# A change to a kernel

A Trainium2 kernel in Tile. Each change is traced through the code before it is run; then its result is given, and at the end why.

## The inputs

From the reference program:

~~~python
D_MODEL = 1024
BATCH = 1
SEQ = 512
DEPTH = 1
N_META = 16
BLOCK = 128
LEAD_PAD = BLOCK - N_META
SB_HEAD_DIM = 64
SB_WIDTH = D_MODEL // 2
SB_HEADS = SB_WIDTH // SB_HEAD_DIM
HG_HEAD_DIM = 128
HG_WIDTH = D_MODEL - SB_WIDTH
HG_HEADS = HG_WIDTH // HG_HEAD_DIM
MIX_WIDTH = SB_WIDTH + HG_WIDTH
IN_SPLITS = [SB_WIDTH, SB_WIDTH, SB_WIDTH, HG_WIDTH, HG_WIDTH, HG_WIDTH, HG_WIDTH]
IN_PROJ_WIDTH = sum(IN_SPLITS)
N_GROUPS = 4
EXPERTS_PER_GROUP = 8
N_EXPERTS = N_GROUPS * EXPERTS_PER_GROUP
TOP_K_IN_GROUP = 2
EXPERT_FF = D_MODEL // 2
MOE_BLOCK = 128
EPS = 1e-6
CHUNK = 64
CONV_CH = D_MODEL
CONV_K = 31
D_INNER = 2 * D_MODEL
HEAD_DIM = 64
N_HEADS = D_INNER // HEAD_DIM
N_GROUPS_2 = 8
HEADS_PER_GROUP = N_HEADS // N_GROUPS_2
D_STATE = 128
SSM_CONV_K = 4
XBC_CH = D_INNER + 2 * N_GROUPS_2 * D_STATE
FFN_HIDDEN = ((8 * D_MODEL // 3 + 255) // 256) * 256
RMS_EPS = 1e-6
LN_EPS = 1e-5
OFF_Z = 2 * CONV_CH
OFF_XBC = OFF_Z + D_INNER
OFF_DT = OFF_XBC + XBC_CH
def setup_inputs(seed=0):
    out = dict(first_inputs(seed))
    for name, value in second_inputs(seed + 1).items():
        if name != "x":
            out[name + "_2"] = value
    return out
def setup_inputs(seed=0):
    import zlib
    import numpy as np
    out = dict(_drawn_inputs(seed))
    spreads = {}
    factors = {'b_router_group': 2.891,
     'b_router_expert': 4.405,
     'gate_b_2': 8.0,
     'glu_b_2': 5.987,
     'conv_dw_b_2': 3.212,
     'conv_ln_b_2': 6.348,
     'conv_pw_b_2': 3.91,
     'ssm_conv_b_2': 2.851}
    for name, (base, spread) in spreads.items():
        noise = np.random.default_rng([zlib.crc32(name.encode()), seed]).standard_normal(out[name].shape)
        drawn = base * np.exp(spread * noise) if base else spread * noise
        out[name] = jnp.asarray(drawn.astype(out[name].dtype))
    for name, factor in factors.items():
        out[name] = (out[name] * factor).astype(out[name].dtype)
    return out
~~~

## The kernel

This version passes the check below. Parts that the changes do not touch are left out, as marked.

~~~python
from contextlib import ExitStack, contextmanager, nullcontext
import concourse.bass as bass
import concourse.tile as tile
from concourse import mybir
from concourse._compat import with_exitstack
F32 = mybir.dt.float32
F32R = mybir.dt.float32r
BF16 = mybir.dt.bfloat16
I32 = mybir.dt.int32
U8 = mybir.dt.uint8
AF = mybir.ActivationFunctionType
OP = mybir.AluOpType
AX = mybir.AxisListType
PSUM = bass.MemoryType.PSUM
DRAM = bass.MemoryType.DRAM
P = 128
D = 1024
T = 512
NT = 4
KD = 8
NMETA = 16
NE = 32
FF = 512
CAP = 64
RA = 4
NB = 8
NC = 4
def dap(t, off, ap):
    return bass.AP(tensor=t.tensor, offset=t.offset + off, ap=ap)
class Ctx:
    pass
class Tags:
    def __init__(self, **pools):
        self.pools, self.n = pools, {}
    def tile(self, shape, dtype, name, tag, bufs=None):
# ... lines 36 to 42 stand in the diff
    nc.gpsimd.iota(rel, pattern=[[1, P]], base=0, channel_multiplier=-1,
                   allow_small_or_imprecise_dtypes=True)
    g.rel = rel
    def cmp(name, op, val=0.0, scale=None, dt=F32):
        t = cp.tile([P, P], dt, name=name)
        if scale is None:
            nc.vector.tensor_scalar(t, rel, val, None, op0=op)
        else:
            nc.vector.tensor_scalar(t, rel, val, scale, op0=op, op1=OP.mult)
        return t
    g.cmp = cmp
    g.ident = cmp("ident", OP.is_equal)
    g.eps = cp.tile([P, 1], F32, name="epsc")
    nc.vector.memset(g.eps, 1e-6)
    g.epsl = cp.tile([P, 1], F32, name="epslc")
    nc.vector.memset(g.epsl, 1e-5)
def more_consts(g):
# ... lines 60 to 62 left out
    g.ones = cp.tile([P, P], F32, name="ones")
    V.memset(g.ones, 1.0)
def rows128(a, nrow, off=0):
    return dap(a, off, [[P, nrow], [1, P]])
def ring_tile(g):
# ... lines 68 to 70 left out
    if g.ringb is not None:
# ... lines 72 to 79 left out
def split(g, w, shape, pool=None):
# ... lines 81 to 84 left out
    hv = hi.rearrange("p (k n) -> p k n", k=shape[0])
    lv = lo.rearrange("p (k n) -> p k n", k=shape[0])
# ... lines 87 to 90 left out
    nc.tensor.matmul(ps, ah, bh, start=first, stop=False)
    nc.tensor.matmul(ps, ah, bl, start=False, stop=False)
    nc.tensor.matmul(ps, al, bh, start=False, stop=last)
def gemm_feat(g, ws, xh, xl, evac):
    for c in range(2 * len(ws)):
        wh, wl = split(g, ws[c // 2][:, :, (c % 2) * P:(c % 2 + 1) * P], (KD, P))
        ps = g.psum.tile([P, 512], F32, name="psg", tag="t4", bufs=5)
        for k in range(KD):
            mm3(g.nc, ps, wh[:, k], wl[:, k], xh[:, k], xl[:, k], k == 0, k == KD - 1)
        evac(c, ps)
def to_feat(g, x, gain, xh, xl, xf=None):
    nc = g.nc
    for k in range(KD):
        ps = g.psum.tile([P, 512], F32, name="pst", tag="g")
        for c in range(NT):
            nc.tensor.transpose(ps[:, c * P:(c + 1) * P], x[:, c, k * P:(k + 1) * P], g.ident)
        gk = gain[:, k:k + 1] if gain is not None else 1.0
        if xh is not None:
            nc.scalar.activation(xh[:, k], ps, AF.Copy, scale=gk)
            nc.vector.scalar_tensor_tensor(xl[:, k], ps, gk, xh[:, k], op0=OP.mult, op1=OP.subtract)
        if xf is not None:
            nc.vector.tensor_copy(xf[:, k], ps)
def norm_chunk(g, pool, src, c, rows=P):
    nc = g.nc
    junk = pool.tile([P, D], F32, name="junk", tag="junk", bufs=1)
    ss = pool.tile([P, 1], F32, name="ss", tag="ss", bufs=4)
    nc.scalar.activation(junk[:rows], src, AF.Square, accum_out=ss[:rows])
    rt = pool.tile([P, 1], F32, name="rt", tag="rt", bufs=4)
    nc.scalar.activation(rt[:rows], ss[:rows], AF.Sqrt, bias=g.eps[:rows], scale=1.0 / D)
    rs = pool.tile([P, 1], F32, name="rs", tag="rs", bufs=4)
    nc.vector.reciprocal(rs[:rows], rt[:rows])
    return rs
@contextmanager
def in_order(g):
    te, tc = g.nc.tensor, g.tc
    saved = te.matmul, te.transpose
    def wrap(f):
        return lambda *a, **k: tc.keep_in_program_order(f(*a, **k))
    try:
        te.matmul, te.transpose = wrap(saved[0]), wrap(saved[1])
        yield
    finally:
        del te.matmul, te.transpose
def gemm_krow(g, src, nk, rowlen, xget, out_feat, evac, banks, tail=0, first=0, more=None, steps=False, kx=3):
    nc = g.nc
    kc = 2
# ... lines 137 to 143 stand in the diff
    def xsplit(k, pool, bufs):
        x = xget(k)
        xh = pool.tile([P, T], F32R, name="kxh", tag="kxh", bufs=bufs)
        xl = pool.tile([P, T], F32R, name="kxl", tag="kxl", bufs=bufs)
        nc.scalar.activation(xh, x, AF.Copy)
        nc.vector.tensor_tensor(xl, x, xh, op=OP.subtract)
        return xh, xl
    def mm(i, k, xs, ws):
        (xh, xl), (wh, wl) = xs, ws
        if out_feat:
            cs = slice(i * P, (i + 1) * P)
            mm3(nc, acc[i], wh[:, cs], wl[:, cs], xh, xl, k == 0, k == nk - 1)
        else:
            c, n = i // 2, i % 2
            cs, ns = slice(c * P, (c + 1) * P), slice(n * 512, n * 512 + 512)
            mm3(nc, acc[i], xh[:, cs], xl[:, cs], wh[:, ns], wl[:, ns], k == 0, k == nk - 1)
    held = []
    order = list(range(first, nk, kc)) + list(range(0, first, kc))
    n = 0
    for k0 in order:
        kt = min(kc, nk - k0)
        w = load_w(g, src, k0 * P, kt, rowlen, 0, 1024)
        for kk in range(kt):
            k = k0 + kk
            pool = more[0] if more is not None and nk - tail <= n < nk - tail + more[1] else None
            wh, wl = split(g, w[:, kk:kk + 1, :], (1, 1024), pool)
            ws = (wh[:, 0], wl[:, 0])
            xs = xsplit(k, pool or g.kx, more[1] if pool else kx)
# ... lines 172 to 177 left out
    if steps:
        with in_order(g):
            todo = []
            for i in range(8):
                for k, xs, ws in held:
                    mm(i, k, xs, ws)
                todo = [e for e in todo if next(e, False) is None]
                e = evac(i, acc[i])
                if next(e, False) is None:
                    todo.append(e)
            while todo:
                todo = [e for e in todo[::-1] if next(e, False) is None][::-1]
        return
    for i in range(8):
        for k, xs, ws in held:
            mm(i, k, xs, ws)
        if held:
            evac(i, acc[i])
    for i in range(8 if not held else 0):
        evac(i, acc[i])
def gemm_tok4(g, ws, xh, xl, evac):
    ps = [g.psum.tile([P, 512], F32, name="pst4", tag="t4", bufs=5) for _ in range(NT)]
    for i in range(KD // 2):
        wh, wl = split(g, ws[i // 2][:, 2 * (i % 2):2 * (i % 2) + 2, :], (2, 512))
        for c in range(NT):
            cs = slice(c * P, (c + 1) * P)
            for kk in range(2):
                k = 2 * i + kk
                mm3(g.nc, ps[c], xh[:, k, cs], xl[:, k, cs], wh[:, kk], wl[:, kk], k == 0, k == KD - 1)
    for c in range(NT):
        evac(c, ps[c])
def phase1(g, I, dbg):
    nc, tc = g.nc, g.tc
    V = nc.vector
    x_ap = I["x"]
    w_in = I["w_in"]
    WROW = 3584
    hpool = g.hst.enter_context(tc.tile_pool(name="hres", bufs=1, side="right"))
    x = hpool.tile([P, NT, D], F32, name="x")
    k_st = ExitStack()
    mixp = g.hst.enter_context(tc.tile_pool(name="mixp", bufs=1, side="right"))
    g.mixp = mixp
    mix = mixp.tile([P, 8, T], F32, name="mix", tag="mix")
    kp = k_st.enter_context(tc.tile_pool(name="p1k", bufs=1, side="right"))
    sbo = k_st.enter_context(tc.tile_pool(name="sbo", bufs=1, side="right"))
    xt_st = ExitStack()
    pa = xt_st.enter_context(tc.tile_pool(name="p1", bufs=1, side="right"))
# ... lines 225 to 231 stand in the diff
    xl = pa.tile([P, KD, T], F32R, name="xl")
    xmT = pa.tile([P, KD, 32], F32, name="xmT")
    g.split = xt_st.enter_context(tc.tile_pool(name="split", bufs=2, side="right"))
    pt = xt_st.enter_context(tc.tile_pool(name="ptmp", bufs=1, side="right"))
    lb_st = ExitStack()
    lbp = lb_st.enter_context(tc.tile_pool(name="lbp", bufs=1, side="right"))
    lb = lbp.tile([P, 512], F32, name="lb")
    lb1 = lbp.tile([P, 512], F32, name="lb1")
    pn_st = ExitStack()
    pn = pn_st.enter_context(tc.tile_pool(name="p1n", bufs=1, side="right"))
    raw = pn.tile([P, P], F32, name="vec1_raw")
    V.memset(raw, 0.0)
    o_gmix, o_sb, o_hg, g.o_gffn = 0, 8, 12, 16
    raw0 = pn.tile([KD, P], F32, name="raw0")
    nc.scalar.dma_start(raw0, rows128(I["g_mix"], KD))
    wf = []
    for c in range(NT):
        nc.sync.dma_start(x[:, c], dap(x_ap, c * P * D, [[D, P], [1, D]]))
        if c % 2:
            wf.append(load_w(g, w_in, c // 2 * 4 * P, 4, WROW, 2048, 512))
    for o, (name, n) in ((0, ("g_mix", 8)), (8, ("sb_gain", 4)), (12, ("hg_gain", 4)), (16, ("g_ffn", 8))):
        nc.sync.dma_start(raw[o:o + n, :], rows128(I[name], n))
    rt0 = pn.tile([P, 1], F32, name="rt0")
    nc.scalar.activation(rt0, g.eps, AF.Sqrt)
    gm = pn.tile([P, D], F32, name="gm")
    for n in range(2):
        ps = g.psum.tile([P, 4, P], F32, name="pgn", tag="g")
        for k in range(4):
            r = o_gmix + 4 * n + k
            nc.tensor.matmul(ps[:, k], g.ident[:KD, r:r + 1].to_broadcast([KD, P]), raw0, start=True, stop=True)
        V.tensor_copy(gm[:, 512 * n:512 * n + 512], ps.rearrange("p k j -> p (k j)"))
    for c in range(NT):
        rs = norm_chunk(g, pn, x[:, c], c)
        xn = pn.tile([P, D], F32, name="xn", bufs=2)
        V.scalar_tensor_tensor(xn, x[:, c], rs, gm, op0=OP.mult, op1=OP.mult)
        for i in range(2):
            ps = g.psum.tile([P, 4, P], F32, name="pst", tag="t4", bufs=5)
# ... lines 269 to 275 left out
    def w_cols(c0):
        return [load_w(g, w_in, 0, KD, WROW, c0 + 256 * r, 256) for r in range(2)]
    vec = g.const.tile([P, P], F32, name="vec1")
    g.vec1 = vec
    ps = g.psum.tile([P, 512], F32, name="psv", tag="g")
    nc.tensor.transpose(ps[:, :P], raw, g.ident)
    V.tensor_copy(vec, ps[:, :P])
    xm = pn.tile([NMETA, D], F32, name="xm")
    nc.sync.dma_start(xm, I["meta_tokens"])
    lg = pn.tile([P, 2, 512], F32, name="lg")
    nc.sync.dma_start(lg, dap(I["lb_logits"], 0, [[0, P], [512, 2], [1, 512]]))
# ... lines 287 to 289 left out
    ps = g.psum.tile([P, 512], F32, name="pst", tag="g")
    for k in range(KD):
        nc.tensor.transpose(ps[:, k * NMETA:(k + 1) * NMETA], xm[:, k * P:(k + 1) * P], g.ident[:NMETA, :NMETA])
    V.tensor_copy(xmT[:, :, :NMETA], ps[:, :KD * NMETA].rearrange("p (k m) -> p k m", k=KD))
# ... lines 294 to 304 left out
    def ctile(name, dt=F32, shape=(P, P)):
        return kp.tile(list(shape), dt, name=name)
# ... lines 307 to 350 left out
    V.tensor_copy(mu, m)
    masks[0] = mu
    zb = kp.tile([1, P], BF16, name="zb")
    V.memset(zb, 0.0)
    pn_st.close()
    def meta_tok(ws):
        ps = g.psum.tile([P, 512], F32, name="psm", tag="t4", bufs=5)
        for r in range(2):
            for i in range(4):
                nc.tensor.matmul(ps[32 * i:32 * i + 32, :], xmT[:, 4 * r + i, :], ws[r][:, i],
                                 start=(r == 0), stop=(r == 1), tile_position=(0, 32 * i))
        s = pt.tile([P, 512], F32, name="mpart", tag="pt")
        V.tensor_copy(s, ps)
        ps = g.psum.tile([P, 512], F32, name="psm", tag="t4", bufs=5)
        nc.tensor.matmul(ps, r4, s, start=True, stop=True)
        return ps
    logf = hgo.tile([P, NT, 512], F32, name="logf")
# ... lines 368 to 374 stand in the diff
    vt = xf[:, :2048].rearrange("p (c n) -> p c n", c=NT)
    kT = xf[:, 2048:].rearrange("p (c n) -> p c n", c=4)
    def f_evac(c, ps, rows=P):
        lf = logf[:, c] if rows == P else lfm
        kk = kin[:, c] if rows == P else kim
        nc.scalar.activation(lf, ps[:rows], AF.Sigmoid)
        nc.scalar.activation(kk, ps[:rows], AF.Sigmoid, scale=-1.0)
        V.tensor_mul(lf, lf, lb1[:rows])
        V.tensor_add(lf, lf, lb[:rows])
        V.tensor_mul(kk, kk, lb1[:rows])
    def silu_to(i):
        def evac(c, ps):
            s = pt.tile([P, 512], F32, name="sig", tag="pt")
            nc.scalar.activation(s, ps, AF.Sigmoid)
            V.tensor_mul(mix[:, i + c], ps, s)
        return evac
    gemm_tok4(g, wf, xh, xl, f_evac)
# ... lines 392 to 395 left out
    hw_ = xt_st.enter_context(tc.tile_pool(name="hgw", bufs=1, side="right"))
    def ht(tag, shape=(P, 512), bufs=1, dt=F32):
        return hw_.tile(list(shape), dt, name=tag, tag=tag, bufs=bufs)
    def head_norm(ps, sq, ones, scale, gain, idx):
        nc.scalar.activation(sq, ps, AF.Square)
        pm = g.psum.tile([P, 512], F32, name="psn", tag="g")
        nc.tensor.matmul(pm, ones, sq, start=True, stop=True)
        nc.scalar.activation(sq, pm, AF.Ln, bias=g.eps, scale=scale)
        nc.scalar.activation(sq, sq, AF.Exp, scale=-0.5)
        V.scalar_tensor_tensor(mix[:, idx], ps, gain, sq, op0=OP.mult, op1=OP.mult)
    def hg_heads(hh):
        H = []
        for h in hh:
            q = Ctx()
            q.hs, q.hq = slice(h * P, (h + 1) * P), mix[:, 4 + h]
            ps = g.psum.tile([P, 512], F32, name="psb", tag="g")
# ... lines 412 to 415 left out
            ps = g.psum.tile([P, 512], F32, name="psk", tag="g")
# ... lines 417 to 428 left out
        def level(q, b, lh, rh):
            pl = g.psum.tile([P, NT, P], F32, name="psl", tag="g")
# ... lines 431 to 457 left out
            nc.scalar.activation(U, dif, AF.Exp, scale=-1.0)
            nc.scalar.activation(dif, dif, AF.Exp)
            nc.gpsimd.tensor_tensor(U, U, q.kt, op=OP.mult)
            V.tensor_tensor(dif, dif, q.hq, op=OP.mult)
            level(q, 0, U, dif)
        for h, q in zip(hh, H):
            ps = g.psum.tile([P, 3, P], F32, name="pss", tag="g")
            for c in range(3):
                nc.tensor.matmul(ps[:, c], trisl, logf[:, c, q.hs], start=True, stop=True)
            kd = ht("kd", (P, 3, P))
            nc.scalar.activation(kd, ps, AF.Exp)
            nc.gpsimd.tensor_tensor(kd, kd, kin[:, :3, q.hs], op=OP.mult)
            pv = g.psum.tile([P, NT, P], F32, name="pkv", tag="g")
            nc.tensor.matmul(pv[:, 3, :], kim[:, q.hs], ihm[:, q.hs], start=True, stop=True)
            for c in range(3):
                nc.tensor.matmul(pv[:, c, :], kd[:, c], ih[:, c, q.hs], start=True, stop=True)
            S = ht("S", (P, NT, P))
# ... lines 475 to 481 stand in the diff
                nc.tensor.matmul(o[:, cs], S[:, c], q.qb[:, cs], start=False, stop=True)
            head_norm(o, ht("sq"), g.ones, 1.0 / P, vec[:, o_hg + h:o_hg + h + 1], 4 + h)
            nc.gpsimd.tensor_tensor(mix[:, 4 + h], mix[:, 4 + h], mix[:, h], op=OP.mult)
    def v_proj():
        w = w_rows(1024)
        gemm_tok4(g, w, xh, xl, lambda c, ps: V.tensor_copy(vt[:, c], ps))
        V.tensor_copy(vm, meta_tok(w))
    def k_proj():
        w = w_cols(512)
        gemm_feat(g, w, xh, xl, lambda c, ps: V.tensor_copy(kT[:, c], ps))
        ps = g.psum.tile([P, 4, 32], F32, name="psm", tag="t4", bufs=5)
        for c in range(4):
            for k in range(KD):
                nc.tensor.matmul(ps[:, c], w[c // 2][:, k, (c % 2) * P:(c % 2 + 1) * P], xmT[:, k],
                                 start=(k == 0), stop=(k == KD - 1))
        V.tensor_copy(kmT, ps)
    def q_proj():
        gemm_feat(g, w_cols(0), xh, xl, lambda c, ps: nc.scalar.activation(qT[:, c], ps, AF.Copy, scale=0.125))
    def softplus(z, out, tmp):
        nc.scalar.activation(tmp, z, AF.Abs)
        nc.scalar.activation(tmp, tmp, AF.Exp, scale=-1.0)
        nc.scalar.activation(tmp, tmp, AF.Ln, bias=1.0)
        V.scalar_tensor_tensor(out, z, 0.0, tmp, op0=OP.max, op1=OP.add)
    def sb_pair(hp):
        run = runs = None
        def parts(name, x, n):
            if n < 256:
                return (x,)
            pool = sp_ if name == "s" else sq_
            hi = pool.tile([P, 2, 512], F32R, name=name + "h", bufs=2)
            lo = pool.tile([P, 2, 512], F32R, name=name + "l", bufs=2)
            V.tensor_copy(hi[:, :, :n], x[:, :, :n])
            (V if name == "s" else nc.gpsimd).tensor_tensor(lo[:, :, :n], x[:, :, :n], hi[:, :, :n], op=OP.subtract)
            return hi, lo
        def minus(zz, name, xs, a, n, last):
            ms = {("tri", 1): ntri, ("tri", 2): ntr, ("ones", 1): nones, ("ones", 2): nor}
# ... lines 518 to 527 stand in the diff
                                 skip_group_check=True)
            if j == 3:
                nc.tensor.matmul(o, zb, zb[:, 0:1].to_broadcast([1, 512]), start=True, stop=False, skip_group_check=True)
            tmp = sp_.tile([P, 2, 512], F32, name="sbt", tag="sbt", bufs=2)
            spt = sp_.tile([P, 2, 512], F32, name="spt", tag="spt", bufs=4)
            softplus(z[:, :, :N], spt[:, :, :N], tmp[:, :, :N])
            dg = spt[:, :, :P]
            nc.gpsimd.affine_select(out=dg, in_=dg, pattern=[[0, 2], [1, P]], compare_op=OP.is_gt,
                                    fill=0.0, base=0, channel_multiplier=-1)
            sums = parts("s", spt, N)
            for a in range(2):
                minus(z[:, a, :N], "tri", sums, a, N, run is None)
                if run is not None:
                    minus(z[:, a, P:N], "ones", runs, a, N - P, True)
            wt = sq_.tile([P, 2, 512], F32, name="wt", tag="wt", bufs=2)
            nc.scalar.activation(wt[:, :, :N], z[:, :, :N], AF.Exp)
            dg = wt[:, :, :P]
            nc.gpsimd.affine_select(out=dg, in_=dg, pattern=[[0, 2], [1, P]], compare_op=OP.is_gt,
                                    fill=0.0, base=0, channel_multiplier=-1)
            if run is not None:
                nc.gpsimd.tensor_tensor(spt[:, :, P:N], spt[:, :, P:N], run[:, :, :N - P], op=OP.add)
            run, runs = spt, (sums if run is None else parts("r", spt, N))
            for a in range(2):
                h = 2 * hp + a
                nc.tensor.matmul(o[64 * a:64 * a + 64, P * j:], vt[:, j, 64 * h:64 * h + 64], wt[:, a, :N],
                                 start=False, stop=False, skip_group_check=True, tile_position=(0, 64 * a))
        zm = g.psum.tile([P, 512], F32, name="zm", tag="g")
        for a in range(2):
            nc.tensor.matmul(zm[32 * a:32 * a + 32, :], kmT[64 * a:64 * a + 64, hp, :],
                             qT[64 * a:64 * a + 64, hp, :], start=True, stop=False, skip_group_check=True,
                             tile_position=(64 * a, 32 * a))
        tmp, spm, wm = (sq_.tile([P, 512], F32, name=n) for n in ("mt", "spm", "wm"))
        softplus(zm[:64], spm[:64], tmp[:64])
        nc.tensor.matmul(zm[:64], ntri32[:64, :64], spm[:64], start=False, stop=False, skip_group_check=True)
        for a in range(2):
            for i, r in enumerate(runs):
# ... lines 564 to 566 left out
        for a in range(2):
            h = 2 * hp + a
            nc.tensor.matmul(o[64 * a:64 * a + 64, :], vm[32 * a:32 * a + 32, 64 * h:64 * h + 64],
                             wm[32 * a:32 * a + 32, :], start=False, stop=True, skip_group_check=True,
                             tile_position=(32 * a, 64 * a))
        head_norm(o, sq_.tile([P, 512], F32, name="sq", bufs=2) if hp < 3 else kT[:, 3], b64, 1.0 / 64,
                  vec[:, o_sb + hp:o_sb + hp + 1], hp)
    pre = nc.scalar.preload_act_table_set("natural_log_exp_and_others")
    tc.keep_in_program_order(pre)
    with tc.issue_after(pre.ins):
# ... lines 577 to 581 left out
        ps = g.psum.tile([P, 512], F32, name="pss", tag="g")
# ... lines 583 to 585 left out
        hg_heads((0, 1))
        k_proj()
        hg_heads((2, 3))
        q_proj()
        v_proj()
        xt_st.close()
        pst_st.close()
        a_st, b_st = ExitStack(), ExitStack()
        sp_ = b_st.enter_context(tc.tile_pool(name="sb", bufs=1, side="right"))
        ntr, nor = (sp_.tile([P, P], F32R, name=n) for n in ("ntr", "nor"))
        V.tensor_copy(ntr, ntri)
        V.tensor_copy(nor, nones)
        nom = sp_.tile([P, 96], F32R, name="nom")
        V.tensor_scalar(nom, nones[:, :96], 0.0, None, op0=OP.mult)
        V.tensor_copy(nom[:, 32:64], nones[:, :32])
        sq_ = b_st.enter_context(tc.tile_pool(name="sb2", bufs=1, side="right"))
        psz = a_st.enter_context(tc.tile_pool(name="ps1z", bufs=1, space=PSUM))
# ... lines 603 to 610 stand in the diff
            sb_pair(hp)
            if hp == 0:
                p3_params(g, g.psum)
        b_st.close()
        k_st.close()
    if dbg is not None and "o_sbT" in dbg:
        for i in range(4):
            nc.sync.dma_start(dbg["o_sbT"][i * P:(i + 1) * P, :], mix[:, i])
            nc.sync.dma_start(dbg["o_hgT"][i * P:(i + 1) * P, :], mix[:, 4 + i])
    h = x
    g.rb = ExitStack()
    ringb = g.rb.enter_context(tc.tile_pool(name="ringb", bufs=NB))
    g.rp = g.rb.enter_context(tc.tile_pool(name="route", bufs=1))
    rt = route_tiles(g)
    mn_st = g.mn_st = ExitStack()
    mnp = mn_st.enter_context(tc.tile_pool(name="mnp", bufs=1))
# ... lines 627 to 639 stand in the diff
    def evac(i, ps):
        got["ps", i] = ps
        if i == 0:
            loads()
        if i >= 6:
            yield from chunk(i // 2, (i % 2,), (ps,))
        elif i % 2:
            yield from chunk(i // 2, (0, 1), (got["ps", i - 1], ps))
    def chunk(c, ns, banks):
        if 0 in ns:
            got["ss"] = g.kx.tile([P, 4], F32, name="ss", tag="ss", bufs=4)
            got["pl"] = banks[0]
        ss, bank = got["ss"], got["pl"]
        pl = bank[:, :36]
        hT = {}
        for n, ps in zip(ns, banks):
            hv = h[:, c, 512 * n:512 * n + 512]
            V.tensor_add(hv, hv, ps)
        yield
        for n, ps in zip(ns, banks):
            for k in range(4):
# ... lines 661 to 669 stand in the diff
            V.tensor_add(ss[:, 2:3], ss[:, 0:1], ss[:, 1:2])
            nc.scalar.activation(ss[:, 3:4], ss[:, 2:3], AF.Ln, bias=g.eps, scale=1.0 / D)
            nc.scalar.activation(rs, ss[:, 3:4], AF.Exp, scale=-0.5)
        yield
        for n in ns:
            for k in range(4):
                nc.tensor.matmul(pl, hT[n][:, k], g.wr[:, 4 * n + k], start=(n + k == 0), stop=(n == 1 and k == 3))
        if 1 not in ns:
            return
        if 1 in ns:
            V.scalar_tensor_tensor(g.L[:, c], pl, rs, g.br, op0=OP.mult, op1=OP.add)
            if g.mnh is None:
                g.mnh = mixp.tile([P, NT, D], F32R, name="mnh", tag="mix")
            mnh = g.mnh
# ... lines 684 to 690 stand in the diff
        if c == 0:
            yield
            yield
            yield
            places(g, rt, 0, bank)
# ... lines 696 to 702 stand in the diff
            first_rows(d)
    def first_rows(c):
        for k in range(KD):
            ks = slice(k * P, (k + 1) * P)
            px = got["pz"][k // 4][:, k // 2 % 2, k % 2]
            nc.tensor.matmul(px, g.mnh[:, c, ks], rt.oh[c], start=(c == 0 and k % 2 == 0), stop=False,
# ... lines 709 to 715 stand in the diff
    w_st.close()
    g.a_st, g.rt = a_st, rt
    g.wi, g.ringb = 0, ringb
    if dbg is not None and "h1" in dbg:
        for c in range(NT):
            nc.sync.dma_start(dbg["h1"][c * P:(c + 1) * P, :], h[:, c])
    return h
def route_consts(g, I):
    nc, V = g.nc, g.nc.vector
    mc = g.const
    def iota_row(name, n, base=0, step=1):
        t = mc.tile([P, n], F32, name=name)
        nc.gpsimd.iota(t, pattern=[[step, n]], base=base, channel_multiplier=0, allow_small_or_imprecise_dtypes=True)
        return t
    g.ios = iota_row("ios", 2 * P)
    g.io32 = iota_row("io32", 32)
    g.io4 = g.io32[:, 0:4]
# ... lines 733 to 743 left out
    nc.scalar.dma_start(g.br[:, 0:4], dap(I["b_router_group"], 0, [[0, P], [1, 4]]))
    nc.scalar.dma_start(g.br[:, 4:36], dap(I["b_router_expert"], 0, [[0, P], [1, 32]]))
    g.gcol = g.vec1[:, g.o_gffn:g.o_gffn + KD]
def route_tiles(g):
    rp, rt = g.rp, Ctx()
    def small(name, *shape):
        return rp.tile([P] + list(shape), F32, name=name)
# ... lines 751 to 757 left out
    rt.oh = [None] * NT
    return rt
def slots(g, rt, d, cs):
    V = g.nc.vector
    for c in cs:
        at = rt.srel[:, :, c, d] if d else rt.far[:, :, c]
        rt.oh[c] = g.rp.tile([P, 2 * P], F32R, name=f"oh{c}", tag=f"oh{c}")
        t = g.rp.tile([P, 2 * P], F32, name="ot_", tag=f"ot{c % 2}")
        V.tensor_scalar(t, g.ios, at[:, 0:1], None, op0=OP.is_equal)
        V.scalar_tensor_tensor(rt.oh[c], g.ios, at[:, 1:2], t, op0=OP.is_equal, op1=OP.add)
def choose(g, rt, c):
# ... lines 769 to 771 left out
    vk = g.kx.tile([P, 2, NE], F32, name="vk", tag="vk", bufs=4)
    k4 = g.kx.tile([P, 4], F32, name="k4", tag="k4", bufs=4)
# ... lines 774 to 788 left out
def places(g, rt, c, bank):
# ... lines 790 to 794 left out
    posj = g.kx.tile([P, 2, NE], F32, name="posj", tag="vk", bufs=4)
    V.tensor_tensor(posj, rt.O[:, :, c], pr[:, None, :].to_broadcast([P, 2, NE]), op=OP.mult)
    V.tensor_reduce(rt.pos[:, :, c], posj, axis=AX.X, op=OP.add)
    ok = g.kx.tile([P, 2], F32, name="ok", tag="k4", bufs=4)
# ... lines 799 to 814 left out
def moe(g, I, h, dbg):
# ... lines 816 to 818 left out
    g.ringc = st.enter_context(tc.tile_pool(name="ringc", bufs=NC, side="right"))
    def pieces():
        for p in range(NE // 2):
            for src in ("w_expert_gate", "w_expert_up"):
                for r in range(2):
                    for e in (2 * p, 2 * p + 1):
                        yield (I[src], r * 4 * P, 4, FF, 0, FF, e * D * FF)
            for n in range(2):
                for e in (2 * p, 2 * p + 1):
                    yield (I["w_expert_down"], 0, 4, D, 512 * n, 512, e * D * FF)
# ... lines 829 to 843 left out
    wk = wk_st.enter_context(tc.tile_pool(name="moew", bufs=1, side="right"))
# ... lines 845 to 847 left out
    for k in range(KD):
        px = g.pz[k // 4][:, k // 2 % 2, k % 2]
# ... lines 850 to 872 left out
    pp = ps2.enter_context(tc.tile_pool(name="ps2", bufs=1, space=PSUM))
    cnt = nc.values_load(rt.cmaxi[0:1, 0:1], min_val=0, max_val=T)
    with tc.If(cnt > CAP):
# ... lines 876 to 888 left out
        with tc.For_i(0, NE, 1) as e:
# ... lines 890 to 892 left out
            wsrc = [I[n][0, bass.ds(e, 1)].rearrange("o (k p) n -> p (o k) n", p=P)
                    for n in ("w_expert_gate", "w_expert_up", "w_expert_down")]
            for f in range(4):
                fs = slice(f * P, (f + 1) * P)
                w1 = wk.tile([P, KD, P], F32, name="ow1", tag="yh")
                w2 = wk.tile([P, KD, P], F32, name="ow2", tag="yl")
                w3 = wk.tile([P, D], F32, name="ow3", tag="og_")
# ... lines 900 to 927 left out
        ps = pp.tile([P, 512], F32, name="pc", tag="c", bufs=2)
# ... lines 929 to 933 left out
        ps = pp.tile([P, 512], F32, name="pl", tag=tag[0], bufs=tag[1])
        nc.tensor.matmul(ps, g.ident, h[:, c, 512 * n:512 * n + 512], start=True, stop=False)
        return ps
    def sums(c, n, ps, ohT, yh, yl):
# ... lines 938 to 941 left out
        nc.gpsimd.tensor_tensor(hp[:, c, ns], tt[:, c, ns], gpr[:, ns], op=OP.mult)
# ... lines 943 to 952 left out
    def gain_rows(name, i, tag):
        o = p3.offs[name][i]
        t = wk.tile([P, D], F32, name="gr", tag=tag)
# ... lines 956 to 974 left out
    def gather():
        xg = [wk.tile([P, 4, 2 * P], F32, name="xg", tag=f"xg{i}") for i in range(2)]
        for kk in range(4):
            px = pp.tile([P, 2, 2 * P], F32, name="px", tag="g", bufs=2)
            for k in range(2):
                ks = slice((2 * kk + k) * P, (2 * kk + k + 1) * P)
                for c in range(NT):
                    nc.tensor.matmul(px[:, k, :], mnh[:, c, ks], rt.oh[c], start=(c == 0), stop=False)
                    nc.tensor.matmul(px[:, k, :], mnl[:, c, ks], rt.oh[c], start=False, stop=(c == NT - 1))
# ... lines 984 to 987 left out
    p3.x2d = g.dram.tile([T, D], F32, name="x2d")
    p3.r1 = g.const.tile([P, NT], F32, name="r1")
    units = []
    for p in range(NE // 2):
# ... lines 992 to 994 left out
        if p % 2 == 0:
            og2 = onehots(p // 2)
            xg = gather() if p else xg0
            if p == NE // 2 - 2:
                mn_st.close()
                hp = tt_st.enter_context(tc.tile_pool(name="hpp", bufs=1, side="right")).tile(
                    [P, NT, D], F32, name="hp")
                tt = g.mixp.tile([P, NT, D], F32, name="tt", tag="mix")
# ... lines 1003 to 1014 left out
        for j in range(2):
            ps = pp.tile([P, FF], F32, name=f"pgu{j}", tag=f"gu{j}")
            for k in range(KD):
                for i in range(2):
                    nc.tensor.matmul(ps[64 * i:64 * i + 64], xg[k // 4][:, k % 4, q0 + 64 * i:q0 + 64 * i + 64],
                                     ws[4 * j + 2 * (k // 4) + i][:, k % 4],
                                     start=(k == 0), stop=(k == KD - 1), tile_position=(0, 64 * i))
# ... lines 1022 to 1036 left out
        yh = wk.tile([P, D], F32R, name="yh")
        yl = wk.tile([P, D], F32R, name="yl")
        for n in range(2):
# ... lines 1040 to 1045 left out
            ps = pp.tile([P, 512], F32, name="py", tag="y", bufs=2)
# ... lines 1047 to 1054 left out
            if last and n == 0:
                for c in range(NT):
                    mm = sums(c, n, rows[c], ohT, yh, yl)
# ... lines 1058 to 1062 left out
    p3.cp = p3.st.enter_context(tc.tile_pool(name="p3c", bufs=1))
# ... lines 1064 to 1066 left out
    xh = p3.xh = xpool.tile([P, KD, T], F32R, name="xh3")
    xl = p3.xl = xpool.tile([P, KD, T], F32R, name="xl3")
    r1s = []
    for c in range(NT):
        sums(c, 1, rows[c], ohT, yh, yl)
        sm = wk.tile([P, 4], F32, name="fsm", bufs=4)
        V.tensor_add(sm[:, 0:2], fs[:, c, 0], fs[:, c, 1])
        V.tensor_scalar(sm[:, 2:3], sm[:, 0:1], 1e-6 / D, 1e-12, op0=OP.mult, op1=OP.add)
        V.scalar_tensor_tensor(sm[:, 2:3], sm[:, 1:2], 1.0 / D, sm[:, 2:3], op0=OP.mult, op1=OP.add)
# ... lines 1076 to 1080 left out
        for i in range(2):
            ps = pp.tile([P, 4, P], F32, name="pst", tag=("g", "y")[i], bufs=2)
            for k in range(4):
                nc.tensor.matmul(ps[:, k], hp[:, c, (4 * i + k) * P:(4 * i + k + 1) * P], dg, start=True, stop=True)
# ... lines 1085 to 1088 left out
    for c in range(NT):
        sm, rr = r1s[c]
        nc.scalar.activation(rr[:, 1:2], sm[:, 0:1], AF.Sqrt, bias=g.eps, scale=1.0 / D)
# ... lines 1092 to 1101 left out
def p3_loads(g, I, pool):
# ... lines 1103 to 1105 left out
    for name, items in (
# ... lines 1107 to 1112 left out
        n = sum(r for _, r in items)
# ... lines 1114 to 1116 left out
        for a, r in items:
            nc.sync.dma_start(raw[r0:r0 + r, :], rows128(I[a], r, off=124 * P if name == "tdw1" else 0))
# ... lines 1119 to 1122 left out
    for a in range(2):
        nc.sync.dma_start(q.dsk[64 * a:64 * a + 64, :], dap(I["d_skip_2"], a, [[0, 64], [2, 16]]))
    q.dtb = g.const.tile([NH, 2], F32, name="dtb")
    nc.sync.dma_start(q.dtb[:, 0:1], dap(I["dt_bias_2"], 0, [[1, NH], [1, 1]]))
    nc.sync.dma_start(q.dtb[:, 1:2], dap(I["a_log_2"], 0, [[1, NH], [1, 1]]))
# ... lines 1128 to 1130 left out
        ps = pp.tile([P, 512], F32, name="psv", tag="g")
# ... lines 1132 to 1143 left out
def phase3(g, I, h, out, dbg):
# ... lines 1145 to 1148 left out
    w2 = I["w_in_2"]
# ... lines 1150 to 1154 left out
    g.psum = pp = ps_st.enter_context(tc.tile_pool(name="ps3", bufs=2, space=PSUM))
# ... lines 1156 to 1158 left out
    o_gb, o_fpre, _ = q.offs["tg"]
# ... lines 1160 to 1164 left out
    def load_cols(src, rowlen, cols):
        w = ring_tile(g)
        n = sum(c for _, c in cols)
        v = w[:, :KD * n].rearrange("p (k n) -> p k n", k=KD)
        o = 0
        for c0, cn in cols:
            nc.sync.dma_start(v[:, :, o:o + cn], dap(src, c0, [[rowlen, P], [P * rowlen, KD], [1, cn]]))
            o += cn
        return v
    def proj(w, c, tag="g", m=P):
        hi = g.split.tile([P, 1024], F32R, name="hi", tag="hi")
        lo = g.split.tile([P, 1024], F32R, name="lo", tag="lo")
        wh = hi[:, :KD * m].rearrange("p (k n) -> p k n", k=KD)
        wl = lo[:, :KD * m].rearrange("p (k n) -> p k n", k=KD)
# ... lines 1179 to 1181 left out
        ps = pp.tile([P, 512], F32, name="psg", tag=tag)
        for k in range(KD):
            mm3(nc, ps[:m], wh[:, k], wl[:, k], xh[:, k], xl[:, k], k == 0, k == KD - 1)
# ... lines 1185 to 1189 left out
    lnp = ln_st.enter_context(tc.tile_pool(name="lnp", bufs=1, side="right"))
    gw_st = ExitStack()
    wk = gw_st.enter_context(tc.tile_pool(name="gw", bufs=2, side="right"))
# ... lines 1193 to 1243 left out
    def conv(ct, vp):
        acc = cv[:, ct]
        V.tensor_scalar(acc, vp[:, 0:T], dww(0, ct), tb[:, o_dwb + ct:o_dwb + ct + 1], op0=OP.mult, op1=OP.add)
        for k in range(1, 31):
            V.scalar_tensor_tensor(acc, vp[:, k:k + T], dww(k, ct), acc, op0=OP.mult, op1=OP.add)
    def group(gi):
# ... lines 1250 to 1260 left out
        for j in range(4):
# ... lines 1262 to 1266 left out
            acc = wk.tile([P, T], F32, name="xacc", tag="t0")
            V.tensor_scalar(acc, xp[:, 0:T], tsc[:, ct:ct + 1], tb[:, o_scb + ct:o_scb + ct + 1],
                            op0=OP.mult, op1=OP.add)
            for k in range(1, 4):
                V.scalar_tensor_tensor(acc, xp[:, k:k + T], tsc[:, 32 * k + ct:32 * k + ct + 1], acc,
                                       op0=OP.mult, op1=OP.add)
            th = wk.tile([P, T], F32, name="xth", tag="t1")
            nc.scalar.activation(th, acc, AF.Tanh, scale=0.5)
            uo = wk.tile([P, T], F32, name=f"u{j}")
            V.scalar_tensor_tensor(uo, th, 1.0, acc, op0=OP.add, op1=OP.mult)
# ... lines 1277 to 1287 left out
        px = [pp.tile([P, 2, 256], F32, name="px3", tag="tr")[:, i] for _ in range(2) for i in range(2)]
# ... lines 1289 to 1307 left out
        S = wk.tile([P, 3, 256], F32, name="S3", bufs=1)
# ... lines 1309 to 1356 left out
        nc.tensor.matmul(pm, g.ones, sq[:, 0], start=True, stop=True)
# ... lines 1358 to 1374 left out
    nc.tensor.matmul(pm, g.ones, s1, start=True, stop=True)
    s2 = lnp.tile([P, T], F32, name="lns2", tag="s")
    for k in range(8):
        V.scalar_tensor_tensor(cv[:, k], pm, -1.0 / D, cv[:, k], op0=OP.mult, op1=OP.add)
# ... lines 1379 to 1383 left out
    nc.tensor.matmul(pm, g.ones, s2, start=True, stop=True)
    rs = lnp.tile([P, T], F32, name="lnr", tag="s")
    nc.scalar.activation(rs, pm, AF.Ln, bias=g.epsl, scale=1.0 / D)
# ... lines 1387 to 1405 left out
    hp2 = h_st.enter_context(tc.tile_pool(name="hres2", bufs=1, side="right"))
    h = hp2.tile([P, NT, D], F32, name="h3")
    m_st = ExitStack()
    kp_ = m_st.enter_context(tc.tile_pool(name="kx", bufs=2, side="right"))
    g.kx = kp_
    mix = kp_.tile([P, 8, T], F32, name="mix", bufs=1)
    kt_st = ExitStack()
    ktp = kt_st.enter_context(tc.tile_pool(name="kt", bufs=2, side="right"))
# ... lines 1414 to 1422 left out
    def so_evac(i, ps):
        if dbg is not None and "ssm" in dbg:
# ... lines 1425 to 1427 left out
        V.scalar_tensor_tensor(mix[:, i], gts[8 + i], 1.0, ps, op0=OP.add, op1=OP.mult)
    def pw_evac(i, ps):
        t = ktp.tile([P, T], F32, name="pwt", tag="pwt")
        nc.scalar.activation(t, ps, AF.Identity, scale=0.5, bias=tb[:, o_pwb + i:o_pwb + i + 1])
        if dbg is not None and "conv" in dbg:
            nc.sync.dma_start(dbg["conv"][i * P:(i + 1) * P, :], t)
        V.scalar_tensor_tensor(t, gts[i], 1.0, t, op0=OP.add, op1=OP.mult)
        V.tensor_add(mix[:, i], mix[:, i], t)
# ... lines 1436 to 1447 left out
    gemm_krow(g, I["ssm_out_w_2"], 16, D, so_get, True, so_evac, B3, tail=2)
    gemm_krow(g, I["conv_pw_w_2"], 8, D, lambda k: cv[:, k], True, pw_evac, B3, tail=2)
# ... lines 1450 to 1452 left out
    more = mk_st.enter_context(tc.tile_pool(name="mk", bufs=2, side="right"))
    np_st = ExitStack()
    np_ = np_st.enter_context(tc.tile_pool(name="nrm4", bufs=1))
    gp = bcast_row(np_, "gpost", I["mix_post_g_2"], D)
    gf = bcast_row(np_, "gfpre", I["ffn_pre_g_2"], D)
    def rms(pool, ss, scale):
        rt = pool.tile([P, 2], F32, name="rt2", tag="rt2", bufs=4)
        V.tensor_add(rt[:, 0:1], ss[:, 0:1], ss[:, 1:2])
        nc.scalar.activation(rt[:, 1:2], rt[:, 0:1], AF.Sqrt, bias=g.eps, scale=1.0 / D)
# ... lines 1462 to 1466 left out
    def add_normed(pool, gain, i, ps, scale, done):
        c, n = i // 2, i % 2
        ns = slice(512 * n, 512 * n + 512)
        if n == 0:
            got["ss"] = pool.tile([P, 2], F32, name="ss2", tag="ss2", bufs=4)
            got["t"] = pool.tile([P, D], F32, name="nt", tag="nt", bufs=3)
        ss, t = got["ss"], got["t"]
        junk = pool.tile([P, 512], F32, name="junk", tag="junk", bufs=1)
        nc.scalar.activation(junk, ps, AF.Square, scale=scale, accum_out=ss[:, n:n + 1])
        V.tensor_tensor(t[:, ns], ps, gain[:, ns], op=OP.mult)
        got[n] = ps
# ... lines 1478 to 1483 left out
    got = {}
    def mo_done(c, n):
        ns = slice(512 * n, 512 * n + 512)
        if n == 0:
            got["s4"] = np_.tile([P, 2], F32, name="ss4", tag="ss4", bufs=4)
            got["hg"] = np_.tile([P, D], F32, name="hg", tag="nt", bufs=3)
        s4, hg = got["s4"], got["hg"]
        junk = np_.tile([P, 512], F32, name="junk", tag="junk", bufs=1)
        nc.scalar.activation(junk, h[:, c, ns], AF.Square, accum_out=s4[:, n:n + 1])
# ... lines 1493 to 1498 left out
        for i in range(2):
            ps = got[i].rearrange("p (k t) -> p k t", k=4)
# ... lines 1501 to 1505 left out
        if dbg is not None and "xmid" in dbg:
            nc.sync.dma_start(dbg["xmid"][c * P:(c + 1) * P, :], h[:, c])
    gemm_krow(g, I["w_out_2"], 8, D, lambda k: mix[:, k], False,
# ... lines 1509 to 1513 left out
    fp = f_st.enter_context(tc.tile_pool(name="ffn", bufs=1, side="right"))
    act = fp.tile([P, HID // P, T], F32, name="act")
    for f in range(HID // P):
        w = load_cols(I["w_gate_up_2"], 2 * HID, [(128 * f, 128), (HID + 128 * f, 128)])
# ... lines 1518 to 1521 left out
    fo = f_st.enter_context(tc.tile_pool(name="fo", bufs=1, side="right"))
    g.kx = f_st.enter_context(tc.tile_pool(name="kx2", bufs=2, side="right"))
    gp2 = bcast_row(fo, "gpost2", I["ffn_post_g_2"], D)
    def fo_done(c, n):
        ns = slice(512 * n, 512 * n + 512)
        nc.sync.dma_start(dap(out, c * P * D + 512 * n, [[D, P], [1, 512]]), h[:, c, ns])
    gemm_krow(g, I["w_down_2"], HID // P, D, lambda k: act[:, k], False,
# ... lines 1529 to 1536 left out
def tile_kernel(ctx: ExitStack, tc: tile.TileContext, I, out, dbg=None, upto=9):
# ... lines 1538 to 1543 left out
    g.dram = ctx.enter_context(tc.tile_pool(name="dram", bufs=1, space=DRAM))
# ... lines 1545 to 1549 left out
    h = phase1(g, I, dbg)
    moe(g, I, h, dbg)
    if upto >= 3:
        phase3(g, I, h, out, dbg)
# ... lines 1554 to 1556 left out
_INS = ['x', 'meta_tokens', 'lb_logits', 'g_mix', 'w_in', 'sb_gain', 'hg_gain', 'w_out', 'g_ffn',
# ... lines 1558 to 1564 left out
def kernel(**inputs):
# ... lines 1566 to 1572 left out
    for name in _INS:
        a = _np.ascontiguousarray(inputs[name])
        arrays[f"in_{name}_dram"] = a
        args[name] = nc.dram_tensor(f"in_{name}_dram", a.shape, _mybir.dt.from_np(a.dtype),
                                    kind="ExternalInput").ap()
    outs = []
    for i, (shape, dtype) in enumerate(_OUTS):
        dt = _mybir.dt.from_np(_np.dtype(dtype))
        outs.append(nc.dram_tensor(f"out_{i}_dram", shape, dt, kind="ExternalOutput").ap())
# ... lines 1582 to 1585 left out
~~~

## The check

Each version is built for the chip and then run in the instruction-level simulator with its race detector on. The run must end, and the outputs must be finite and agree with the reference within bounds. A version can fail by a data race, a semaphore race, a deadlock, NaN or inf, wrong values, a read of memory that it has not written, or a refusal by the build. The simulator fills memory that was never written with NaN and refuses most reads of bytes that still belong to an earlier tile. Tile gives a tile its slot at its first write; tiles of one tag take their slots in the order in which the code first writes them, while other ready work may be reordered; a deadlock over slots is found when the kernel is built.

## Change 1, to the kernel above

~~~diff
--- before.py
+++ after.py
@@ -36,7 +36,7 @@
         ps = self.pools[tag]
         i = self.n[tag] = self.n.get(tag, -1) + 1
         p = ps[i % len(ps)]
-        return p.tile(shape, dtype, name=name, tag=tag, bufs=bufs or ps.count(p))
+        return p.tile(shape, dtype, name=name, tag=tag, bufs=ps.count(p) if len(ps) > 1 else bufs)
 def make_consts(g):
     nc, cp = g.nc, g.const
     rel = cp.tile([P, P], F32, name="rel")
@@ -137,7 +137,7 @@
     acc = []
     for tag in banks:
         if tag[0] == "2":
-            t = g.psum.tile([P, 2, 512], F32, name="acc" + tag, tag=tag[1:], bufs=g.psum_z if tag == "2z" else 3)
+            t = g.psum.tile([P, 2, 512], F32, name="acc" + tag, tag=tag[1:], bufs=3)
             acc += [t[:, 0], t[:, 1]]
         else:
             acc.append(g.psum.tile([P, 512], F32, name="acc" + tag, tag=tag))
@@ -225,7 +225,7 @@
     ps_st = ExitStack()
     psg = ps_st.enter_context(tc.tile_pool(name="ps1g", bufs=2, space=PSUM, side="right"))
     pst_st = ExitStack()
-    g.psum = Tags(g=[psg, psg], ho=[psg], t4=[pst_st.enter_context(tc.tile_pool(name="ps1", bufs=1, space=PSUM))])
+    g.psum = Tags(g=[psg], ho=[psg], t4=[pst_st.enter_context(tc.tile_pool(name="ps1", bufs=1, space=PSUM))])
     hg_st = ExitStack()
     hgo = hg_st.enter_context(tc.tile_pool(name="hgo", bufs=1))
     xh = pa.tile([P, KD, T], F32R, name="xh")
@@ -368,7 +368,7 @@
     kin = hgo.tile([P, NT, 512], F32, name="kin")
     ih = hgo.tile([P, NT, 512], F32, name="ih")
     lfm, kim, ihm = (hgo.tile([NMETA, 512], F32, name=n) for n in ("lfm", "kim", "ihm"))
-    vm = sbo.tile([P, 512], F32, name="vm")
+    vm = kp.tile([P, 512], F32, name="vm")
     qT = sbo.tile([P, 4, T], F32, name="qT")
     kmT = sbo.tile([P, 4, 32], F32, name="kmT")
     xf = x.rearrange("p c d -> p (c d)")
@@ -475,7 +475,7 @@
             V.tensor_copy(S[:, 0], pv[:, 3])
             for c in range(3):
                 V.scalar_tensor_tensor(S[:, c + 1], S[:, c], q.eb[:, c:c + 1], pv[:, c], op0=OP.mult, op1=OP.add)
-            o = g.psum.tile([P, 512], F32, name="oh", tag="ho")
+            o = g.psum.tile([P, 512], F32, name="oh", tag="ho", bufs=1)
             for c in range(NT):
                 cs = slice(c * P, (c + 1) * P)
                 nc.tensor.matmul(o[:, cs], ih[:, c, q.hs], q.sc[:, c], start=True, stop=False)
@@ -518,10 +518,10 @@
             for i, x in enumerate(xs):
                 nc.tensor.matmul(zz, ms[name, len(xs)], x[:, a, :n], start=False,
                                  stop=(last and i == len(xs) - 1), skip_group_check=True)
-        o = g.psum.tile([P, 512], F32, name="o", tag="o")
+        o = g.psum.tile([P, 512], F32, name="o", tag="o", bufs=1)
         for j in (3, 2, 1, 0):
             N = T - P * j
-            z = g.psum.tile([P, 2, 512], F32, name="z", tag="z")
+            z = g.psum.tile([P, 2, 512], F32, name="z", tag="z", bufs=3)
             for a in range(2):
                 nc.tensor.matmul(z[:, a, :N], kT[64 * a:64 * a + 64, hp, P * j:P * j + P],
                                  qT[64 * a:64 * a + 64, hp, P * j:], start=True, stop=False,
@@ -603,8 +603,7 @@
         ps_st.close()
         hg_st.close()
         pso = a_st.enter_context(tc.tile_pool(name="ps1o", bufs=1, space=PSUM, side="right"))
-        g.psum = Tags(z=[psz, psz], g=[psz, pso], o=[pso, pso])
-        g.psum_z = None
+        g.psum = Tags(z=[psz, psz, pso], g=[psz], o=[pso])
         route_consts(g, I)
         p3_loads(g, I, kp)
         for hp in range(4):
@@ -627,13 +626,15 @@
     mnl = g.mnl = mnp.tile([P, NT, D], F32R, name="mnl")
     g.mnh = None
     w_st = ExitStack()
+    late = w_st.enter_context(tc.tile_pool(name="late", bufs=1, side="right"))
+    wr = late.tile([P, KD, 36], F32, name="wr")
     g.split = w_st.enter_context(tc.tile_pool(name="split1", bufs=4, side="right"))
     g.kx = w_st.enter_context(tc.tile_pool(name="kx0", bufs=1, side="right"))
     got = {}
     def loads():
         for c in range(NT):
             nc.scalar.dma_start(x[:, c], dap(x_ap, c * P * D, [[D, P], [1, D]]))
-        g.wr = g.kx.tile([P, KD, 36], F32, name="wr")
+        g.wr = wr
         nc.scalar.dma_start(g.wr[:, :, 0:4], dap(I["w_router_group"], 0, [[4, P], [4 * P, KD], [1, 4]]))
         nc.scalar.dma_start(g.wr[:, :, 4:36], dap(I["w_router_expert"], 0, [[32, P], [32 * P, KD], [1, 32]]))
         V.tensor_tensor(g.wr, g.wr, g.gcol[:, :, None].to_broadcast([P, KD, 36]), op=OP.mult)
@@ -661,9 +662,9 @@
                 kk = 4 * n + k
                 nc.tensor.transpose(ps[:, k * P:(k + 1) * P], h[:, c, kk * P:(kk + 1) * P], g.ident)
         for n, ps in zip(ns, banks):
-            hT[n] = g.kx.tile([P, 4, P], F32, name="hT", bufs=3)
+            hT[n] = late.tile([P, 4, P], F32, name="hT", bufs=3)
             V.tensor_copy(hT[n], ps.rearrange("p (k t) -> p k t", k=4))
-            junk = g.kx.tile([P, 512], BF16, name="junk")
+            junk = late.tile([P, 512], BF16, name="junk")
             nc.scalar.activation(junk, h[:, c, 512 * n:512 * n + 512], AF.Square, accum_out=ss[:, n:n + 1])
         if 1 in ns:
             rs = g.rsn[:, c:c + 1]
@@ -684,7 +685,7 @@
             nc.scalar.activation(mnh[:, c], h[:, c], AF.Copy, scale=rs)
             for n in range(2):
                 v = slice(512 * n, 512 * n + 512)
-                t = g.kx.tile([P, 512], F32, name="mnt")
+                t = late.tile([P, 512], F32, name="mnt")
                 nc.scalar.activation(t, h[:, c, v], AF.Copy, scale=rs)
                 nc.gpsimd.tensor_tensor(mnl[:, c, v], t, mnh[:, c, v], op=OP.subtract)
         choose(g, rt, c)
@@ -696,7 +697,7 @@
         got[c] = bank
         if c < NT - 1:
             return
-        got["pz"] = [g.psum.tile([P, 2, 2, 2 * P], F32, name="pz", tag="z") for _ in range(2)]
+        got["pz"] = [g.psum.tile([P, 2, 2, 2 * P], F32, name="pz", tag="z", bufs=3) for _ in range(2)]
         for d in range(NT):
             if d < NT - 1:
                 places(g, rt, d + 1, got[d + 1])
@@ -709,7 +710,7 @@
                              skip_group_check=True)
             nc.tensor.matmul(px, mnl[:, c, ks], rt.oh[c], start=False, stop=(c == NT - 1 and k % 2 == 1),
                              skip_group_check=True)
-    gemm_krow(g, I["w_out"], KD, D, lambda k: mix[:, k], False, evac, ("2z", "2z", "g", "g", "o", "o"),
+    gemm_krow(g, I["w_out"], KD, D, lambda k: mix[:, k], False, evac, ("2z", "2z", "2z", "g", "o"),
               tail=3, first=4, steps=True, kx=4)
     fullest(g, rt, got["pl"])
     g.pz = got["pz"]
~~~

### Trace

1. The diff, hunk by hunk.
 - `Tags.tile`: the slot count becomes `ps.count(p)` for lists longer than one, else the caller's `bufs`, possibly None.
 - `gemm_krow`: "2..." banks pass `bufs=3`; `g.psum_z` goes.
 - Phase 1 `Tags`: `g=[psg]` instead of `[psg, psg]`.
 - `vm` moves from `sbo` to `kp` (2048 B per partition).
 - "ho", "o" and `z` get explicit `bufs` of 1, 1, 3.
 - Attention `Tags`: `z=[psz, psz, pso], g=[psz], o=[pso]`.
 - A new pool `late` takes `wr`, `hT`, `junk`, `mnt` from `kx0`.
 - "pz" passes `bufs=3`.
 - The `w_out` banks become three "2z", one "g", one "o".

2. Does the first PSUM period still fit 8 banks? Before: "g" had `count` 2 in `psg`, "ho" 1, t4 5. After: "g" has one pool in its list and passes None, so `psg`'s `bufs=2` holds; "ho" passes 1; every printed t4 call passes 5. The sum is 2+1+5 = 8 again. None as `bufs` falling back to the pool's count is the ordinary default of an omitted argument.

3. Attention period. A `z` tile is [P, 2, 512] F32, 4096 B, two 2 KiB banks. `psz` holds two z (4 banks) and one "g", 5 in all. `pso` holds one z (2 banks) and one "o", 3 in all. That makes 8. `psz` is opened while `psg` still holds 3 banks on the right: 5+3 = 8. `pso` opens after `ps_st.close()` and takes those 3. The old split was also 5 and 3. The `bufs=3` argument for z is ignored because its list has three entries, so neither pool asks for three z slots.

4. Rotation of z. `Tags.n` starts at -1 in the new object, so the first tile is i=0. Pairs hp 0..3 make four each, i=0..15. In pair 0: i=0 psz, 1 psz, 2 pso, 3 psz. The GEMM takes i=16 (16%3=1, psz), 17 (2, pso), 18 (0, psz): call them A, B, C. They occupy all three slots, as required for eight live accumulators: A is acc 0,1; B is acc 2,3; C is acc 4,5; "g" is acc 6; "o" is acc 7.

5. Can one "g" slot deadlock attention? Per pair, `zm` is written, read by `softplus` and later turned into `wm`; only then comes the matmul of `wm` into `o`, which feeds `head_norm`. The `pm` tile in `head_norm` is first written from `sq`, which reads the finished `o`. So the last reader of `zm` precedes `pm` by data. `pm` is read by the Ln, then the next `zm` follows. `p3_params` takes "psv" from the same tag between pairs 0 and 1; its evacuation lines are left out. Nothing printed holds two "g" tiles open.

6. Can one "o" slot deadlock? The next pair's `o` is first written by the `zb` matmul at `j == 3`. The preceding `o` is released by the `V.scalar_tensor_tensor(mix[:, idx], ps, ...)` of its `head_norm`, whose inputs (`sq`, `pm`) come from work earlier in code and need no tile of the next pair. The next pair's z may run ahead, but the earlier pair's four z tiles come first within that tag. The `spt` (4), `wt` (2) and `sh`/`sl` (2) rings likewise serve the earlier pair first. The wait is a cost only.

7. Entry to the GEMM. Acc 7 now waits for the `o` of hp=3, and acc 6 for its `pm`. Does hp=3's tail need anything the GEMM holds? Its matmuls read `kT`, `qT`, `vm`, `wm`, all attention tiles. The GEMM's early k values are 4..7 through `first=4`; they queue behind, without a back edge.

8. Now the sharp place: `got["pz"]` asks for two z tiles while routing still reads the accumulators. They are i=19 (psz) and i=20 (pso). The banks kept are `got[c]`: chunk 0 acc 0 (A), chunk 1 acc 2 (B), chunk 2 acc 4 (C), chunk 3 acc 6 ("g").
 - pz[0] needs A or C. Chunk 0 calls `places(g, rt, 0, bank)` after three extra yields: made at i=1, second step at i=2, `choose` at i=3, then i=4, 5, and `places` at i=6. So A is finished before chunk 3 ends. By strict rotation, the psz sequence numbers are A = 10+1 = 11, C = 12, pz[0] = 13: A's slot in either reading.
 - pz[1] must have B. At d=0 the code runs `places(g, rt, 1, got[1])`, B's last use, and only then `first_rows(0)`, whose k=4..7 first write pz[1]. The matmuls are held in program order by `in_order`, and that order agrees.
 - `places(2)` uses C and `places(3)` uses acc 6, after pz begins; neither slot is taken by pz.

 No cycle forms.

9. `fullest(g, rt, got["pl"])`: "pl" was last set in chunk 3's `0 in ns` step, acc 6, still alive. Chunk 3 spans acc 6 ("g", psz) and acc 7 ("o", pso), separate one-bank tiles; its `pl` lies in acc 6 alone.

10. Zero regions. The Trainium skill's page on PSUM says `first_mm` clears the bits of the whole bank in the written quadrants. `px = pz[k // 4][:, k // 2 % 2, k % 2]` puts two k values in one bank, and the start flag is on even k at c=0 only; the odd k then finds clear bits and overwrites. The move of pz[1] to `pso` changes the address, not the pairing.

11. `late`. It precedes `split1` and `kx0` on the right, inside `w_st`. The bytes moved are wr 8*36*4 = 1152, hT 3*2048, junk 1024, mnt 2048; all leave `kx0`, so the sum stays. `wr` is named before its slot exists but first written by the DMAs in `loads()`, at evac 0, then scaled by V, then read by the `pl` matmuls. `hT` keeps 3 slots; `junk` and `mnt` keep 1. `late` overlays the closed `kp` region; Tile orders the new writes after the old accessors.

12. `vm` in `kp`: written in `v_proj`, while `kp` is open (closed by `k_st` after pair 3), read at partitions 32a in `sb_pair`. `kp` grows and `sbo` shrinks by the same 2048 B, under the same stack.

13. Removal of `g.psum_z`: the "2z" accumulators go through `Tags`, which ignores 3. `B3` for phase 3 is left out; "2..." entries other than "2z" had 3 already.

14. Weighing. The riskiest new access is pz[1] taking B's only `pso` slot; it is closed by `places(g, rt, d + 1, got[d + 1])` standing before `first_rows(d)`. Bank counts equal 8 at each period, and single "g"/"o" slots have ordered lifetimes. The remaining doubt is left-out users of tag "g". The forecast is a pass.

Verdict before the run: it passes the check (chance of passing: 86 in 100).

### Result

The version passed the check.

## Why change 1 passed

A near version failed with a data race:

~~~text
PsumBankConflict: PSUM bank conflict (core 0): PE WRITE(z_1893) and the earlier PE WRITE(z_1893) both use PSUM bank 0, partitions 0-31, and nothing orders them: the earlier instruction is PE instruction #964 and engine PE is only synchronized with PE instructions through #963. PSUM collision: two Tensor Engine matmuls from different row tiles (stationary operands at SBUF partitions 0 and 64, tiling mode 64x128) write the same PSUM bank quadrant (partitions 0-127 and 0-127) without ordering. The PE array runs different row tiles of one tiling mode concurrently; on trn2 this is NRT error 1004 (PSUM_COLLISION) at 4 or more fp32 columns per matmul and silently wrong sums at 1-2 columns.
[cut]
~~~

From that version to this one (the hunks that bear on the fault; 13 others are left out):

~~~diff
--- before.py
+++ after.py
@@ -519,12 +519,11 @@
                 nc.tensor.matmul(zz, ms[name, len(xs)], x[:, a, :n], start=False,
                                  stop=(last and i == len(xs) - 1), skip_group_check=True)
-        o = g.psum.tile([P, 512], F32, name="o", tag="o")
+        o = g.psum.tile([P, 512], F32, name="o", tag="o", bufs=1)
         for j in (3, 2, 1, 0):
             N = T - P * j
-            one = 2 * N <= 512
-            z = g.psum.tile([P, 2, 256 if one else 512], F32, name="z", tag="s" if one else "z")
+            z = g.psum.tile([P, 2, 512], F32, name="z", tag="z", bufs=3)
             for a in range(2):
                 nc.tensor.matmul(z[:, a, :N], kT[64 * a:64 * a + 64, hp, P * j:P * j + P],
-                                 qT[64 * a:64 * a + 64, hp, P * j:], start=not (one and a), stop=False,
+                                 qT[64 * a:64 * a + 64, hp, P * j:], start=True, stop=False,
                                  skip_group_check=True)
             if j == 3:
~~~

The easiest place to break is the pair of score matmuls in `sb_pair`. For a = 0 and 1 they read `kT[64 * a:64 * a + 64, ...]`, so their stationary operands start at partitions 0 and 64. These are two row tiles of mode 64x128, and no wait is placed between them.

What keeps them apart is the shape in `z = g.psum.tile([P, 2, 512], F32, name="z", tag="z", bufs=3)`. Each half is 512 × 4 = 2048 bytes, one whole bank, so `z[:, 0]` and `z[:, 1]` never share one. The kernel before the change had the same shape; this change edits that line but only adds `bufs`.

The near version used `[P, 2, 256 if one else 512]` with `one = 2 * N <= 512`. That holds for N = 128 and 256 (j = 3 and 2), where 2 × 256 × 4 = 2048 bytes puts both halves in one bank. Its message names two PE writes of a `z` tile in bank 0, operands at partitions 0 and 64, unordered; likely the j = 3 pair. Disjoint columns did not help.

The rule is in the message and in the Trainium skill's PSUM page: different row tiles of one tiling mode must not write one bank quadrant at once. The `zm` pair also uses two row tiles in one bank, but its outputs lie in different quadrants. The page quotes AWS forbidding the whole bank; the passing run does not settle that for the chip.

The trace in hindsight. The forecast was right. The outcome rested on steps 3 to 8: bank totals of 8, the rotation of z, and pz[1] reusing B's slot after its last `places`; these recount correctly.

The trace did not consider the near version's fault, though this change leaves the shape of z as it was. Step 3 records that z fills "two 2 KiB banks" but never asks which row tiles write them, and step 14 names pz[1] as the riskiest access instead.

The result settles, for the build and the simulator, that the left-out users of tag "g" (`p3_params`, step 5) do not deadlock on one slot and that the left-out `B3` (step 13) works. Step 2's fallback for `bufs=None` and step 11's placement of `late` over `kp` were assumed; the run gave no failure there.

To carry over. When a change resizes or re-pools a PSUM tile written by matmuls of one tiling mode whose stationary operands start at partitions 0 and 64, with nothing ordering them, check that the two outputs do not fall in one bank quadrant, even at disjoint columns.
